# A change to a kernel

A Trainium2 kernel in raw Bass. Each change is traced through the code before it is run; then its result is given, and at the end why.

## The inputs

From the reference program:

~~~python
D_MODEL = 2048
BATCH = 1
SEQ = 256
DEPTH = 1
HEAD_DIM = 128
N_MIX_HEADS = D_MODEL // HEAD_DIM
NSA_HEADS = N_MIX_HEADS // 2
NSA_KV_GROUPS = 2
NSA_HPG = NSA_HEADS // NSA_KV_GROUPS
NSA_CMP_STRIDE = 16
NSA_CMP_LEN = 2 * NSA_CMP_STRIDE
NSA_SEL_BLOCK = 64
NSA_TOPN = 16
NSA_WINDOW = 512
NSA_FORCE_BONUS = 1.0e4
MOBA_HEADS = N_MIX_HEADS - NSA_HEADS
MOBA_BLOCK = 256
MOBA_TOPK = 3
Q_BLK = 64
MEM_LEN = 256
XA_HEADS = 4
XA_DIM = 128
PEER_HEADS = 8
PEER_NKEYS = 128
PEER_NEXPERTS = PEER_NKEYS * PEER_NKEYS
PEER_QDIM = 256
PEER_TOPK = 16
PEER_TOK_BLK = 128
DN_ALPHA = (2 * DEPTH) ** 0.25
DN_BETA = (8 * DEPTH) ** -0.25
LN_EPS = 1e-5
NSA_Q_COLS = NSA_HEADS * HEAD_DIM
NSA_KV_COLS = NSA_KV_GROUPS * HEAD_DIM
NSA_GATE_COLS = NSA_HEADS * 3
MOBA_COLS = MOBA_HEADS * HEAD_DIM
IN_SPLITS = [NSA_Q_COLS] + [NSA_KV_COLS] * 6 + [NSA_GATE_COLS] + [MOBA_COLS] * 3
IN_COLS = sum(IN_SPLITS)
kernel_name = 'nsa_moba_peer_deepnorm_hybrid'
def setup_inputs(seed: int = 0) -> dict:
    key = jax.random.key(seed)
    ks = jax.random.split(key, 24)
    nrm = lambda k, shape, s: jax.random.normal(k, shape, jnp.float32) * s
    L = DEPTH
    return {
        'x': nrm(ks[0], (BATCH, SEQ, D_MODEL), 1.0),
        'mem': nrm(ks[1], (BATCH, MEM_LEN, D_MODEL), 1.0),
        'w_in': nrm(ks[2], (L, D_MODEL, IN_COLS), D_MODEL ** -0.5),
        'cmp_pe_k': nrm(ks[3], (L, NSA_CMP_LEN, HEAD_DIM), 0.1),
        'cmp_w1_k': nrm(ks[4], (L, NSA_CMP_LEN, HEAD_DIM, HEAD_DIM), (NSA_CMP_LEN * HEAD_DIM) ** -0.5),
        'cmp_w2_k': nrm(ks[5], (L, HEAD_DIM, HEAD_DIM), HEAD_DIM ** -0.5),
        'cmp_pe_v': nrm(ks[6], (L, NSA_CMP_LEN, HEAD_DIM), 0.1),
        'cmp_w1_v': nrm(ks[7], (L, NSA_CMP_LEN, HEAD_DIM, HEAD_DIM), (NSA_CMP_LEN * HEAD_DIM) ** -0.5),
        'cmp_w2_v': nrm(ks[8], (L, HEAD_DIM, HEAD_DIM), HEAD_DIM ** -0.5),
        'w_out': nrm(ks[9], (L, NSA_Q_COLS + MOBA_COLS, D_MODEL), DN_BETA * (NSA_Q_COLS + MOBA_COLS) ** -0.5),
        'ln1_g': 1.0 + nrm(ks[10], (L, D_MODEL), 0.01),
        'ln1_b': nrm(ks[11], (L, D_MODEL), 0.01),
        'xa_wq': nrm(ks[12], (L, D_MODEL, XA_HEADS * XA_DIM), D_MODEL ** -0.5),
        'xa_wkv': nrm(ks[13], (L, D_MODEL, 2 * XA_HEADS * XA_DIM), D_MODEL ** -0.5),
        'xa_wo': nrm(ks[14], (L, XA_HEADS * XA_DIM, D_MODEL), DN_BETA * (XA_HEADS * XA_DIM) ** -0.5),
        'ln2_g': 1.0 + nrm(ks[15], (L, D_MODEL), 0.01),
        'ln2_b': nrm(ks[16], (L, D_MODEL), 0.01),
        'peer_wq': nrm(ks[17], (L, D_MODEL, PEER_HEADS * PEER_QDIM), D_MODEL ** -0.5),
        'peer_subkeys': nrm(ks[18], (L, PEER_HEADS, 2, PEER_NKEYS, PEER_QDIM // 2), (PEER_QDIM // 2) ** -0.5),
        'peer_u': nrm(ks[19], (L, PEER_NEXPERTS, D_MODEL), D_MODEL ** -0.5),
        'peer_v': nrm(ks[20], (L, PEER_NEXPERTS, D_MODEL), DN_BETA),
        'ln3_g': 1.0 + nrm(ks[21], (L, D_MODEL), 0.01),
        'ln3_b': nrm(ks[22], (L, D_MODEL), 0.01),
    }
def setup_inputs(seed=0):
    import zlib
    import numpy as np
    out = dict(_drawn_inputs(seed))
    spreads = {}
    factors = {'cmp_pe_k': 7.832, 'ln3_g': 5.529, 'ln3_b': 5.651}
    for name, (base, spread) in spreads.items():
        noise = np.random.default_rng([zlib.crc32(name.encode()), seed]).standard_normal(out[name].shape)
        drawn = base * np.exp(spread * noise) if base else spread * noise
        out[name] = __import__('jax').numpy.asarray(drawn.astype(out[name].dtype))
    for name, factor in factors.items():
        out[name] = (out[name] * factor).astype(out[name].dtype)
    return out
~~~

## The kernel

This version passes the check below. Parts that the changes do not touch are left out, as marked.

~~~python
from contextlib import ExitStack
import concourse.bass as bass
from concourse import mybir
F32 = mybir.dt.float32
F32R = mybir.dt.float32r
U32 = mybir.dt.uint32
ALU = mybir.AluOpType
ACT = mybir.ActivationFunctionType
AX_X = mybir.AxisListType.X
P = 128
T = 256
TT = T // P
D = 2048
KO = D // P
NQ = D // 512
HD = 128
NSA_H, MOBA_H, GROUPS = 8, 8, 2
CMP_STRIDE, CMP_LEN = 16, 32
N_CMP = T // CMP_STRIDE - 1
XA_H = 4
PEER_H, NKEYS, TOPK = 8, 128, 16
SCALE = float(HD) ** -0.5
ALPHA = 2.0 ** 0.25
# ... lines 24 to 40 left out
EARLY_G = 5
S_U0 = 97
S_V0 = S_U0 + 8 * EARLY_G
S_PEER = S_V0 + 8 * EARLY_G
GROUPS_P = 16
# ... lines 46 to 55 stand in the diff
GATHERS = PAIRS * NS // P
BUFS = 3
N_NQ, N_GATE, N_MQK, N_XK, N_XQ, N_PQ, N_U = 8, 16, 17, 33, 37, 41, 57
B_KS, B_KW, B_NQ, B_MQ = 0, 2, 4, 12
# ... lines 60 to 66 left out
DEEP = 3
QUAD = 4
STAGE_T = 16
SQ = STAGE_T // QUAD
N_STAGE = ND // STAGE_T
QUADS = ND // QUAD
# ... lines 73 to 79 stand in the diff
    def done(self, ins):
        ins.then_inc(self.sem, 1)
        self.n += 1
    def settle(self):
        self.eng.wait_ge(self.sem, self.n)
def build(nc, a):
    with ExitStack() as ctx:
        def sb(name, shape, dt=F32, c=ctx):
            return c.enter_context(nc.sbuf_tensor(name, shape, dt))
        def sem(name):
            return ctx.enter_context(nc.semaphore(name))
        bank = [ctx.enter_context(nc.psum_tensor(f"bank{i}", [P, 512], F32)) for i in range(8)]
        with ExitStack() as c0:
            ring_raw = sb("ring_raw", [P, R, 2048], c=c0)
            ring_hi = sb("ring_hi", [P, R, 2048], F32R, c0)
# ... lines 95 to 100 stand in the diff
        hrow = sb("hrow", [P, D])
        ident = sb("ident", [P, P])
        stats = sb("stats", [P, TT, NQ, 6])
        mv2 = sb("mv2", [P, TT, 2])
        rstd = sb("rstd", [P, TT])
        with ExitStack() as c0:
            act_raw = sb("act_raw", [P, KO, T], c=c0)
        with ExitStack() as c0:
            CW = T + 16
# ... lines 110 to 117 left out
        hres = sb("hres", [P, TT, D])
# ... lines 119 to 151 left out
            xm = sb("xm", [P, XA_H, 2], c=c1)
            xr = sb("xr", [P, XA_H, 2], c=c1)
        with ExitStack() as c2:
# ... lines 155 to 161 stand in the diff
        eidx = sb("eidx", [P, GATHERS], U32)
# ... lines 163 to 169 stand in the diff
            sif = sb("sif", [P, 16, TOPK], F32, c3)
            tv = sb("tv", [P, TT, PEER_H, TOPK], c=c3)
            tj = sb("tj", [P, PEER_H, TOPK], U32, c3)
            tji = sb("tji", [P, 2, PEER_H, TOPK], U32, c3)
            tjf = sb("tjf", [P, 2, PEER_H, TOPK], F32, c3)
            pick = sb("pick", [P, TT, 3, PEER_H, TOPK], c=c3)
            eixf = sb("eixf", [P, PAIRS], c=c3)
            eix = sb("eix", [P, PAIRS], U32, c3)
            gsum = sb("gsum", [P, TT, PEER_H], c=c3)
            subk = sb("subk", [P, 16, P], c=c3)
            sc = sb("sc", [P, 16, P], c=c3)
        with ExitStack() as c3:
# ... lines 182 to 195 stand in the diff
        hi_ready = sem("hi_ready")
        lo_ready = sem("lo_ready")
        slots_done = sem("slots_done")
        tb_out = sem("tb_out")
# ... lines 200 to 206 left out
        dve_nb = sem("dve_nb")
# ... lines 208 to 211 left out
        gb_landed = sem("gb_landed")
# ... lines 213 to 261 left out
        idx_out = sem("idx_out")
        oh1_ready = sem("oh1_ready")
        oh2_ready = sem("oh2_ready")
        g_mm = sem("g_mm")
# ... lines 266 to 274 stand in the diff
        eix_ready = sem("eix_ready")
        eidx_landed = sem("eidx_landed")
        gpair_landed = sem("gpair_landed")
        row_landed = [sem(f"row_landed{i}") for i in range(BUFS)]
        row_used = sem("row_used")
        wpair_gelu = sem("wpair_gelu")
# ... lines 281 to 287 stand in the diff
            for s in range(R):
                k = slice(4 * s, 4 * s + 4)
                sp.dma_start(act_raw[:, k, :], a["xT"][:, k, :]).then_inc(x_landed[s], 16)
                sp.dma_start(ring_raw[:, s, :], a["stream"][s]).then_inc(landed[s], 16)
            rounds = (S_U0 - R) // R
            with sp.Fori(0, rounds) as i:
                for r in range(R):
                    sp.wait_ge(lo_ready, i * R + (r + 1))
                    sp.dma_start(ring_raw[:, r, :], a["stream"][i * R + (R + r)]).then_inc(landed[r], 16)
            for s in range(R + rounds * R, S_U0):
                sp.wait_ge(lo_ready, s - R + 1)
                sp.dma_start(ring_raw[:, s % R, :], a["stream"][s]).then_inc(landed[s % R], 16)
            sp.wait_ge(lo_ready, S_U0)
            for x in range(RP):
# ... lines 302 to 311 stand in the diff
                sp.dma_start(a["out"].rearrange("(t p) d -> p t d", p=P)[:, :, cols], hres[:, :, cols]).then_inc(stored, 16)
            sp.wait_ge(stored, 16 * NQ)
        @block.gpsimd
        def _(pool):
            st = Steps(pool, pool_step)
            st.done(pool.memset(ident[:], 0.0))
# ... lines 318 to 355 left out
            for half in range(2):
                pool.dma_start(hrow[half * NS:(half + 1) * NS, :], hres[NS:P, 1, :]).then_inc(hrow_landed, 16)
            pool.wait_ge(eix_ready, 1)
            for half in range(2):
                pool.dma_start(eidx[half * NS:(half + 1) * NS, :],
                               eix[NS:P, half * GATHERS:(half + 1) * GATHERS]).then_inc(eidx_landed, 16)
            pool.wait_ge(eidx_landed, 32)
            for n in range(2 * GATHERS):
                if n >= BUFS:
                    pool.wait_ge(row_used, n - BUFS + 1)
                if n == BUFS:
                    pool.wait_ge(pick_ready, TT)
                    for half in range(2):
                        pool.dma_start(gpair[half * NS:(half + 1) * NS, :],
                                       pick[NS:P, 1, 2].rearrange("p h k -> p (h k)")[:, half * GATHERS:(half + 1) * GATHERS]
                                       ).then_inc(gpair_landed, 16)
# ... lines 372 to 382 stand in the diff
            ring = (ring_hi, ring_lo)
            act = (actT_hi, actT_lo)
            def block_slot(s, n, lap=None, fresh=None, tiles=(0, KO)):
                if tiles[0] == 0:
                    pe.wait_ge(lo_ready, s + 1 if lap is None else lap + (s + 1))
                for k in range(*tiles):
                    if fresh and k % 4 == 0:
                        pe.wait_ge(act_lo, fresh[k // 4])
                    for i, (w, x) in enumerate(PASSES):
                        last = pe.matmul(bank[n % 2][:, 0:T], ring[w][:, s % R, k * P:(k + 1) * P], act[x][:, k, :],
                                         start=(k == 0 and i == 0), stop=(k == KO - 1 and i == 2))
                if tiles[1] == KO:
                    last.then_inc(slots_done, 1)
            def row_slot(s, q, nq, outs, fresh=None):
# ... lines 397 to 400 left out
                for t in range(TT):
                    for j in range(4):
                        k = 4 * q + j
                        for n, (x, w) in enumerate(PASSES):
                            last = pe.matmul(outs[t][:, :], act[x][:, k, t * P:(t + 1) * P],
# ... lines 406 to 409 left out
            def pair(m):
                return bank[2 + 2 * (m % 2)], bank[3 + 2 * (m % 2)]
# ... lines 412 to 415 left out
            def compress(kv):
                out = bank[6 + kv]
                pe.wait_ge(blocks_lo, kv + 1)
                for half in range(2):
                    s = (S_W1K, S_W1V)[kv] + half
                    pe.wait_ge(lo_ready, s + 1)
                    for j in range(16):
# ... lines 423 to 426 left out
                        last = pe.matmul(out[:, 0:32], w[1], blocks_hl[:, l, 0, :], start=False, stop=(l == CMP_LEN - 1),
# ... lines 428 to 558 left out
            for h in range(XA_H):
# ... lines 560 to 562 left out
                for kb in range(2):
                    for t in range(TT):
                        c = kb * T + t * P
                        last = pe.transpose(bank[6 + h % 2][:, c:c + P], xp[:, h, t * T + kb * P:t * T + kb * P + P], ident[:])
# ... lines 567 to 570 left out
                for kb in range(2):
                    last = pe.matmul(bank[h % 2][:, 0:T], xv[:, kb, h * HD:(h + 1) * HD], xpT[:, h % 2, kb * T:(kb + 1) * T],
# ... lines 573 to 587 left out
            pe.wait_ge(tb_out, N_U)
            pe.wait_ge(dve_nb, 16)
            pe.wait_ge(subk_landed, 16)
            for t in range(TT):
                for b in range(16):
                    last = pe.matmul(bank[4 * t + b // 4][:, (b % 4) * P:(b % 4 + 1) * P], pq[:, b, t * P:(t + 1) * P],
                                     subk[:, b, :], start=True, stop=True)
                last.then_inc(key_psum, 1)
            pe.wait_ge(key_out, 4)
            pe.wait_ge(h2_ready, 8)
            def early_slot(k, tiles=(0, KO)):
                if tiles[0] == 0:
                    pe.wait_ge(tb_out, N_U + k - 1)
                    pe.wait_ge(x_part[k % RP], 16 * (k // RP + 1))
                for ko in range(*tiles):
# ... lines 603 to 609 stand in the diff
                pe.wait_ge(pick_ready, t + 1)
                for c in range(3):
                    last = pe.transpose(bank[2 + t][:, c * P:(c + 1) * P], pick[:, t, c].rearrange("p h k -> p (h k)"), ident[:])
                last.then_inc(idx_psum, 1)
            early_slot(CHOICE_S - 1)
            for n in range(QUADS):
                pe.wait_ge(oh1_ready, n + 1)
                pe.wait_ge(oh2_ready, n + 1)
                if n >= 4:
                    pe.wait_ge(g_out, n - 3)
                for j in range(QUAD):
                    last = pe.matmul(bank[4 + n % 4][:, j * P:(j + 1) * P], oh2[:, n % 2, j, :], oh1[:, n % 2, j, :],
                                     start=True, stop=True)
                last.then_inc(g_mm, 1)
# ... lines 624 to 681 stand in the diff
            def high(s, lap=None):
                r, laps = s % R, 16 * (s // R + 1)
                act.wait_ge(landed[r], laps if lap is None else lap * (16 // R) + laps)
                if lap is not None:
                    act.wait_ge(slots_done, lap + (s - AHEAD))
                elif s >= R:
                    act.wait_ge(slots_done, s - AHEAD)
                act.copy(ring_hi[:, r, :], ring_raw[:, r, :]).then_inc(hi_ready, 1)
# ... lines 690 to 692 left out
            def rows_out(s, m, dst):
                act.wait_ge(slots_done, s + 1)
                for t in range(TT):
                    act.copy(dst(t), bank[2 + 2 * (m % 2) + t][:, :]).then_inc(act_nb, 1)
            def block_out(s, n, dst, scale=None, lap=None):
                act.wait_ge(slots_done, s + 1 if lap is None else lap + (s + 1))
                if scale is None:
                    ins = act.copy(dst, bank[n % 2][:, 0:T])
                else:
                    ins = act.mul(dst, bank[n % 2][:, 0:T], scale)
# ... lines 703 to 826 left out
            for h in range(XA_H):
# ... lines 828 to 832 left out
                act.copy(actT_hi[:, h, :], bank[h % 2][:, 0:T]).then_inc(act_hi, 1)
# ... lines 834 to 837 left out
            for q in range(4):
                for t, n in ((0, P), (1, ND - P)):
                    act.wait_ge(ht_done, 8 + 2 * q + t + 1)
                    turned = bank[HT_BANKS[q % 2][t]][:].rearrange("p (k t) -> p k t", k=4)
                    act.copy(actT_hi[:, 4 * q:4 * q + 4, t * P:(t + 1) * P], turned).then_inc(act_hi, 1)
                    act.copy(h2T[:, 4 * q:4 * q + 4, t * P:t * P + n], turned[:, :, 0:n]).then_inc(h2_ready, 1)
# ... lines 844 to 846 left out
                block_out(S_PQ + b, N_PQ + b, pq[:, b, :])
            act.wait_ge(key_psum, 1)
# ... lines 849 to 855 stand in the diff
                if k == CHOICE_S - 4:
                    for t in (1, 0):
                        act.wait_ge(tv_ready, TT - t)
                        act.activation(pick[:, t, 2], tv[:, t], ACT.Exp).then_inc(te_done, 1)
                if k == CHOICE_S - 2:
                    for t in range(TT):
                        act.wait_ge(idx_psum, t + 1)
                        act.copy(idxT[:, :, t * P:(t + 1) * P],
                                 bank[2 + t][:, 0:384].rearrange("p (c t) -> p c t", c=3)).then_inc(idx_out, 1)
            for n in range(QUADS):
                sn, q4 = n // SQ, n % SQ
                b = sn % 2
                if q4 == 0 and sn >= 2:
                    act.wait_ge(stage_out[b], 16 * (sn // 2))
                act.wait_ge(g_mm, n + 1)
                act.copy(stage[:, b, :, q4 * QUAD:(q4 + 1) * QUAD],
# ... lines 872 to 905 stand in the diff
            st = Steps(dve, dve_step)
            def low(s, lap=None):
                r = s % R
                dve.wait_ge(hi_ready, s + 1 if lap is None else lap + (s + 1))
                dve.tensor_tensor(ring_lo[:, r, :], ring_raw[:, r, :], ring_hi[:, r, :].bitcast(F32),
                                  ALU.subtract).then_inc(lo_ready, 1)
# ... lines 912 to 923 left out
            def blocks_sum(kv):
                dve.wait_ge(const_landed, 32)
                for g in range(GROUPS):
                    src = cmpT[:, 2 * kv + g, 0:CW]
                    windows = bass.AP(src.tensor, src.offset, [src.ap[0], [1, CMP_LEN], [CMP_STRIDE, 16]])
                    ins = dve.tensor_tensor(blocks[:, :, 16 * g:16 * g + 16], windows,
# ... lines 930 to 1037 left out
            def add_rows(s, bank0, j, scale, nb, stat):
                for t in range(TT):
                    h = hres[:, t, j * 512:(j + 1) * 512]
                    dve.scalar_tensor_tensor(out=h, in0=h, scalar=scale, in1=bank[bank0 + t][:, :], op0=ALU.mult,
                                             op1=ALU.add).then_inc(dve_nb, 1)
                if stat:
                    dve.wait_ge(dve_nb, nb)
                    for t in range(TT):
                        st.done(dve.bn_stats(stats[:, t, j, :], hres[:, t, j * 512:(j + 1) * 512]))
            def norm(gains, n, meanwhile=()):
                spare = list(meanwhile)
                st.settle()
                for t in range(TT):
                    st.done(dve.bn_aggr(mv2[:, t, :], stats[:, t].rearrange("p j c -> p (j c)")))
                st.settle()
                st.done(dve.tensor_scalar(rstd[:], mv2[:, :, 1], EPS, None, ALU.add))
                st.settle()
                dve.reciprocal(rstd[:], rstd[:]).then_inc(var_ready, 1)
                if spare:
                    spare.pop(0)()
                dve.wait_ge(gb_landed, 32 * n)
                for j in range(NQ + 1):
                    if j == 1:
                        dve.wait_ge(rstd_ready, n)
                    marked = st.n
                    if j < NQ:
                        c = slice(j * 512, (j + 1) * 512)
                        for t in range(TT):
                            st.done(dve.scalar_tensor_tensor(out=hres[:, t, c], in0=hres[:, t, c], scalar=mv2[:, t, 0:1],
                                                             in1=gains[:, 0, c], op0=ALU.subtract, op1=ALU.mult))
                    if j:
                        c = slice((j - 1) * 512, j * 512)
                        dve.wait_ge(dve_step, marked)
                        for t in range(TT):
                            dve.scalar_tensor_tensor(out=hres[:, t, c], in0=hres[:, t, c], scalar=rstd[:, t:t + 1],
# ... lines 1073 to 1078 stand in the diff
                    if hi_first == A_XO:
                        dve.wait_ge(h2_ready, 2 * kq + t + 1)
                    sl = (slice(None), slice(4 * kq, 4 * kq + 4), slice(t * P, (t + 1) * P))
# ... lines 1082 to 1146 left out
            for t in (1, 0):
# ... lines 1148 to 1168 left out
                count = iota_row[:, 0:TOPK].unsqueeze(1).unsqueeze(1).broadcast_to(SQUARES)
# ... lines 1170 to 1185 left out
            for t in range(TT):
                st.done(dve.tensor_reduce(gsum[:, t], pick[:, t, 2], AX_X, ALU.add))
            st.settle()
            st.done(dve.reciprocal(gsum[:], gsum[:]))
# ... lines 1190 to 1197 stand in the diff
                    dve.wait_ge(hrow_landed, 32)
                if n == GATHERS:
                    dve.wait_ge(wpair_gelu, 1)
                    dve.wait_ge(gpair_landed, 32)
                    dve.tensor_tensor(wpair[:], wpair[:], gpair[:], ALU.mult).then_inc(wpair_ready, 1)
                    dve.wait_ge(wpair_ready, 1)
                    dve.wait_ge(row_used, GATHERS)
                dve.wait_ge(row_landed[b], 16 * (n // BUFS + 1))
                if n < GATHERS:
                    ins = dve.scalar_tensor_tensor(out=rows[:, b, :], in0=rows[:, b, :], scalar=1.0, in1=hrow[:], op0=ALU.mult,
                                                   op1=ALU.mult, accum_out=apair[:, k:k + 1])
                elif n == GATHERS:
                    ins = dve.tensor_scalar(hrow[:], rows[:, b, :], wpair[:, k:k + 1], None, ALU.mult)
                else:
                    dve.wait_ge(row_used, n)
                    ins = dve.scalar_tensor_tensor(out=hrow[:], in0=rows[:, b, :], scalar=wpair[:, k:k + 1], in1=hrow[:],
# ... lines 1214 to 1216 left out
            def gathers(upto):
                nonlocal seen
                while seen < min(upto, 2 * GATHERS):
                    gathered(seen)
                    seen += 1
            dve.wait_ge(idx_out, 2)
            for n in range(QUADS):
                if n >= 2:
                    dve.wait_ge(g_mm, n - 1)
                for j in range(QUAD):
                    tok = n * QUAD + j
                    ins = dve.tensor_scalar(oh1[:, n % 2, j, :], iota_row[:], idxT[:, 0, tok:tok + 1], idxT[:, 2, tok:tok + 1],
                                            ALU.is_equal, ALU.mult)
                ins.then_inc(oh1_ready, 1)
                dve.tensor_tensor(oh2[:, n % 2], iota_row[:].unsqueeze(1).broadcast_to([P, QUAD, P]),
# ... lines 1232 to 1288 stand in the diff
        g = h // (NSA_H // GROUPS)
        units.append((B_NQ + h, B_KS + g, h, g * HD))
        units.append((B_NQ + h, B_KW + g, h, 256 + g * HD))
        units.append((B_MQ + 2 * h, B_MQ + 2 * h + 1, NSA_H + h, 512 + h * HD))
    return units
def lay_out(x):
# ... lines 1295 to 1305 left out
    stream = np.zeros((N_SLOTS, P, 2048), np.float32)
# ... lines 1307 to 1315 left out
    stream[S_XK:S_XV] = columns(f["xa_wkv"][0][:, 0:512])
    stream[S_XV:S_XQ] = rows(f["xa_wkv"][0][:, 512:1024])
    stream[S_XQ:S_XO] = columns(f["xa_wq"][0])
    stream[S_XO:S_PQ] = rows(f["xa_wo"][0])
    stream[S_PQ:S_U0] = columns(f["peer_wq"][0])
# ... lines 1321 to 1327 stand in the diff
    pe = np.ascontiguousarray(np.stack([f["cmp_pe_k"][0].T, f["cmp_pe_v"][0].T], axis=1))
    turned = lambda z: np.ascontiguousarray(z[0].T.reshape(KO, P, T).transpose(1, 0, 2))
    return {
        "stream": stream,
# ... lines 1332 to 1351 left out
~~~

## The check

Each version is built for the chip and then run in the instruction-level simulator with its race detector on. The run must end, and the outputs must be finite and agree with the reference within bounds. A version can fail by a data race, a semaphore race, a deadlock, NaN or inf, wrong values, a read of memory that it has not written, or a refusal by the build. The simulator fills memory that was never written with NaN and refuses most reads of bytes that still belong to an earlier tile.

## Change 1, to the kernel above

~~~diff
--- before.py
+++ after.py
@@ -46,10 +46,12 @@
 LATE_G = GROUPS_P - EARLY_G
 PER_G = 16
 N_SLOTS = S_PEER + LATE_G * PER_G
-N_EXPERT = N_SLOTS - S_U0
+N_EARLY = 8 * EARLY_G
 R = 4
 AHEAD = R - 1
 RP = 8
+RV = 4
+RH = 3
 ND = 192
 NS = T - ND
 PAIRS = PEER_H * TOPK
@@ -73,7 +75,9 @@
 WHILE_LOADING = 4
 CHOICE_S = 8 * EARLY_G - QUADS // 4 - WHILE_LOADING
 GELU_G = 8
+GELU_I = 4
 IN_G, IN_LOADING, IN_V0, IN_LATE = 6, 6, 16, 10
+IN_LATE_U = 7
 class Steps:
     def __init__(self, eng, sem):
         self.eng, self.sem, self.n = eng, sem, 0
@@ -95,6 +99,11 @@
             ring_lo = sb("ring_lo", [P, R, 2048], F32R, c0)
             actT_hi = sb("actT_hi", [P, KO, T], F32R, c0)
             actT_lo = sb("actT_lo", [P, KO, T], F32R, c0)
+        with ExitStack() as c0:
+            sb("below_split", [P, RV, 2048], c=c0)
+            split_a = sb("split_a", [P, RH - 1, 2, 2048], F32R, c0)
+            late_raw = sb("late_raw", [P, RP - RV, 2048], c=c0)
+            gb3 = sb("gb3", [P, 2, D], c=c0)
         experts = sb("experts", [P, RP, 2048])
         early = sb("early", [P, 32, T])
         rows = sb("rows", [P, BUFS, D])
@@ -155,7 +164,7 @@
             pq = sb("pq", [P, 16, T], c=c2)
         with ExitStack() as c2:
             stage = sb("stage", [P, 2, P, STAGE_T], c=c2)
-        gb3 = sb("gb3", [P, 2, D])
+        split_b = sb("split_b", [P, 2, 2048], F32R)
         h2T = sb("h2T", [P, KO, ND])
         idxT = sb("idxT", [P, 3, T])
         iota_row = sb("iota_row", [P, P])
@@ -163,7 +172,7 @@
         gpair = sb("gpair", [P, GATHERS])
         apair = sb("apair", [P, GATHERS])
         wpair = sb("wpair", [P, GATHERS])
-        sel = sb("sel", [P, P])
+        fold = sb("fold", [P, NS + P])
         with ExitStack() as c3:
             sv = sb("sv", [P, 16, TOPK], c=c3)
             si = sb("si", [P, 16, TOPK], U32, c3)
@@ -182,14 +191,30 @@
             oh1 = sb("oh1", [P, 2, QUAD, P], c=c3)
             oh2 = sb("oh2", [P, 2, QUAD, P], c=c3)
         with ExitStack() as c3:
-            accT = sb("accT", [P, KO, ND], c=c3)
-            wE = sb("wE", [P, 8, ND], c=c3)
+            w_split = sb("w_split", [P, 8, 2 * ND], F32R, c3)
+            wt = sb("wt", [P, 2, ND], c=c3)
+            accC = sb("accC", [P, D], c=c3)
             gbuf = sb("gbuf", [P, 2, N_STAGE, 4, STAGE_T], F32, c3)
             ga = sb("ga", [P, 2, ND], c=c3)
         SQUARES = [P, PEER_H, TOPK, TOPK]
         def early_chunk(k):
             flat = early[:].rearrange("p c t -> p (c t)")
             return flat[:, k * ND:(k + 1) * ND]
+        def raw_slot(n):
+            if n < N_EARLY:
+                return experts[:, n % RP, :], x_part[n % RP], n // RP + 1
+            if n < 2 * N_EARLY:
+                m = n - N_EARLY
+                return experts[:, m % RV, :], x_part[m % RV], N_EARLY // RP + m // RV + 1
+            k = n - 2 * N_EARLY
+            if k % RP < RV:
+                return experts[:, k % RP, :], x_part[k % RP], N_EARLY // RP + N_EARLY // RV + k // RP + 1
+            return late_raw[:, k % RP - RV, :], late_part[k % RP - RV], k // RP + 1
+        def v_slot(m):
+            return N_EARLY + m if m < N_EARLY else 2 * N_EARLY + PER_G * ((m - N_EARLY) // 8) + 8 + (m - N_EARLY) % 8
+        def v_split(m):
+            slot = split_b[:] if m % RH == 0 else split_a[:, m % RH - 1]
+            return slot[:, 0, :], slot[:, 1, :]
         cand = pq[:, 0:8, :].rearrange("p h (i j) -> p h i j", i=TOPK)
         hot = pq[:, 8:16, :].rearrange("p h (i j) -> p h i j", i=TOPK)
         landed = [sem(f"landed{r}") for r in range(R)]
@@ -266,9 +291,17 @@
         g_out = sem("g_out")
         stage_out = [sem(f"stage_out{i}") for i in range(2)]
         g_landed = [sem(f"g_landed{i}") for i in range(2)]
+        wt_ready = sem("wt_ready")
+        w_hi = sem("w_hi")
         w_ready = sem("w_ready")
+        late_part = [sem(f"late_part{i}") for i in range(RP - RV)]
+        v_hi = sem("v_hi")
+        v_lo = sem("v_lo")
+        v_used = sem("v_used")
+        v_bank = sem("v_bank")
+        c_out = sem("c_out")
         x_part = [sem(f"x_part{i}") for i in range(RP)]
-        x_done = sem("x_done")
+        u_done = sem("u_done")
         v_out = sem("v_out")
         h2_ready = sem("h2_ready")
         hrow_landed = sem("hrow_landed")
@@ -281,7 +314,7 @@
         wpair_ready = sem("wpair_ready")
         back_ready = sem("back_ready")
         stored = sem("stored")
-        gdram = nc.dram_tensor("gate_matrix", (P, N_STAGE, P, STAGE_T), F32, kind="Internal").ap()
+        gdram = nc.dram_tensor("gate_matrix", (P, P // 4, N_STAGE, 4 * STAGE_T), F32, kind="Internal").ap()
         block = ctx.enter_context(nc.Block())
         @block.sync
         def _(sp):
@@ -302,10 +335,22 @@
                 if x == R:
                     sp.wait_ge(slots_done, S_U0)
                 sp.dma_start(experts[:, x, :], a["stream"][S_U0 + x]).then_inc(x_part[x], 16)
-            with sp.Fori(0, N_EXPERT // RP - 1) as i:
-                for x in range(RP):
-                    sp.wait_ge(x_done, i * RP + (x + 1))
-                    sp.dma_start(experts[:, x, :], a["stream"][i * RP + (S_U0 + RP + x)]).then_inc(x_part[x], 16)
+            for n in range(RP, N_SLOTS - S_U0):
+                m, k = n - N_EARLY, n - 2 * N_EARLY
+                if m < RV:
+                    sp.wait_ge(u_done, n - RP + 1 if m < 0 else N_EARLY - RP + RV * (RP // RV - 2) + m + 1)
+                elif k < RV:
+                    sp.wait_ge(v_lo, m - RV + 1)
+                elif k < RP:
+                    sp.wait_ge(wt_ready, N_EARLY)
+                else:
+                    g, i = (k - RP) // PER_G, (k - RP) % PER_G
+                    if i < 8:
+                        sp.wait_ge(u_done, N_EARLY + 8 * g + i + 1)
+                    else:
+                        sp.wait_ge(v_lo, N_EARLY + 8 * g + i - 8 + 1)
+                tile, landing, _ = raw_slot(n)
+                sp.dma_start(tile, a["stream"][S_U0 + n]).then_inc(landing, 16)
             for j in range(NQ):
                 sp.wait_ge(ln_ready, 16 + 2 * (j + 1))
                 cols = slice(j * 512, (j + 1) * 512)
@@ -372,11 +417,9 @@
                 table, k = (a["peer_u"], n) if n < GATHERS else (a["peer_v"], n - GATHERS)
                 pool.indirect_dma_start(rows[:, n % BUFS, :], None, table,
                                         bass.IndirectOffsetOnAxis(ap=eidx[:, k:k + 1], axis=0)).then_inc(row_landed[n % BUFS], 16)
-                if n == GATHERS:
-                    for b in range(2):
-                        pool.wait_ge(stage_out[b], 16 * (N_STAGE // 2))
-                    for j, name in enumerate(("ln3_g", "ln3_b")):
-                        pool.dma_start(gb3[:, j, :], a[name].partition_broadcast(P)).then_inc(gb_landed, 16)
+            pool.wait_ge(row_used, 2 * GATHERS)
+            for j, name in enumerate(("ln3_g", "ln3_b")):
+                pool.dma_start(gb3[:, j, :], a[name].partition_broadcast(P)).then_inc(gb_landed, 16)
         @block.tensor
         def _(pe):
             PASSES = ((0, 0), (0, 1), (1, 0))
@@ -603,7 +646,7 @@
                     last = pe.matmul(bank[(N_U + k) % 2][:, 0:ND], experts[:, k % RP, ko * P:(ko + 1) * P], h2T[:, ko, :],
                                      start=(ko == 0), stop=(ko == KO - 1))
                 if tiles[1] == KO:
-                    last.then_inc(x_done, 1)
+                    last.then_inc(u_done, 1)
             for k in range(CHOICE_S - 1):
                 early_slot(k)
             for t in range(TT):
@@ -624,58 +667,70 @@
                 early_slot(CHOICE_S + n // 4, (4 * (n % 4), 4 * (n % 4) + 4))
             for k in range(8 * EARLY_G - WHILE_LOADING, 8 * EARLY_G):
                 early_slot(k)
-            def back(j):
-                pe.wait_ge(v_out, 2 * (NQ * (GROUPS_P - 1) + j + 1))
+            def split_products(c, hi, lo, banks, first, final):
+                both, small = banks
+                pe.matmul(both[:, :], w_split[:, c, 0:P], hi, start=first, stop=False, skip_group_check=True)
+                pe.matmul(both[:, :], w_split[:, c, 2 * P:3 * P], hi, start=False, stop=False, skip_group_check=True)
+                pe.matmul(small[:, :], w_split[:, c, P:2 * P], hi, start=first, stop=False, skip_group_check=True)
+                pe.matmul(both[:, :], w_split[:, c, 0:P], lo, start=False, stop=final, skip_group_check=True)
+                return pe.matmul(small[0:ND - P, :], w_split[:, c, P:ND], lo, start=False, stop=final, skip_group_check=True)
+            pe.wait_ge(idx_out, 2)
+            for c in range(N_EARLY):
+                pe.wait_ge(w_ready, c + 1)
+                pe.wait_ge(v_lo, c + 1)
+                hi, lo = v_split(c)
+                final = c == N_EARLY - 1
+                for j in V0_LAST if final else V0_FIRST:
+                    if c == 0 and j == 1:
+                        pe.wait_ge(g_out, QUADS)
+                    if c == 0 and j == 3:
+                        pe.wait_ge(tb_out, N_U + N_EARLY)
+                    cols = slice(j * 512, (j + 1) * 512)
+                    last = split_products(c % 8, hi[:, cols], lo[:, cols], [bank[b] for b in V0_BANKS[j]], c == 0, final)
+                    if final and j != V0_LAST[-1]:
+                        last.then_inc(v_bank, 1)
+                last.then_inc(v_used, 1)
+            def folded(j):
+                pe.wait_ge(v_out, 4 + 2 * (NQ * (LATE_G - 1) + j + 1))
                 if j >= 2:
-                    pe.wait_ge(dve_nb, 16 + 2 * (j - 1))
-                out = [bank[b] for b in ((6, 7) if j % 2 == 0 else (0, 1))]
-                for d in range(4):
-                    pe.transpose(out[0][:, d * P:(d + 1) * P], accT[:, 4 * j + d, 0:P], ident[:])
-                pe.matmul(out[1][:, :], sel[:], hrow[:, j * 512:(j + 1) * 512], start=True, stop=False, skip_group_check=True)
-                for d in range(4):
-                    last = pe.matmul(out[1][0:ND - P, d * P:(d + 1) * P], accT[:, 4 * j + d, P:ND], ident[:], start=False,
-                                     stop=True, skip_group_check=True)
-                last.then_inc(back_ready, 1)
-            def weigh_experts(g, x0, lap, per, last_group=False):
+                    pe.wait_ge(dve_nb, 16 + j - 1)
+                cols = slice(j * 512, (j + 1) * 512)
+                pe.matmul(bank[6 + j % 2][:, :], fold[:, 0:P], accC[:, cols], start=True, stop=False)
+                pe.matmul(bank[6 + j % 2][:, :], fold[:, NS:NS + P], hrow[:, cols], start=False, stop=True).then_inc(back_ready, 1)
+            for g in range(LATE_G):
+                for i in range(8):
+                    c = N_EARLY + 8 * g + i
+                    tile, landing, count = raw_slot(2 * N_EARLY + PER_G * g + i)
+                    if c == N_EARLY:
+                        pe.wait_ge(v_out, 1)
+                        pe.wait_ge(c_out, 1)
+                    else:
+                        pe.wait_ge(tb_out, N_U + c - 1)
+                    pe.wait_ge(landing, 16 * count)
+                    for ko in range(KO):
+                        last = pe.matmul(bank[(N_U + c) % 2][:, 0:ND], tile[:, ko * P:(ko + 1) * P], h2T[:, ko, :],
+                                         start=(ko == 0), stop=(ko == KO - 1))
+                    last.then_inc(u_done, 1)
+                if g == 0:
+                    pe.wait_ge(c_out, NQ)
                 for j in range(NQ):
-                    outs = pair(j)
-                    if lap:
-                        pe.wait_ge(v_out, g * 8 + (2 * (NQ * lap + j) - 2))
-                    elif j >= 2:
-                        pe.wait_ge(v_out, g * 8 + (2 * j - 2))
+                    pe.wait_ge(v_out, 4 + max(0, 2 * (NQ * g + j - 1)))
                     for half in range(2):
-                        x = x0 + 2 * j + half
-                        pe.wait_ge(x_part[x % RP], g * (16 * per // RP) + 16 * (x // RP + 1))
+                        m = N_EARLY + 8 * g + 2 * j + half
+                        pe.wait_ge(v_lo, m + 1)
+                        hi, lo = v_split(m)
                         for c4 in range(4):
                             c = 4 * half + c4
                             if j == 0:
-                                pe.wait_ge(w_ready, g * 8 + (8 * lap + c + 1))
-                            for d in range(4):
-                                last = pe.matmul(outs[d // 2][:, (d % 2) * ND:(d % 2 + 1) * ND],
-                                                 experts[:, x % RP, c4 * 512 + d * P:c4 * 512 + (d + 1) * P], wE[:, c, :],
-                                                 start=(c == 0 and d % 2 == 0), stop=(c == 7), skip_group_check=True)
-                        last.then_inc(x_done, 1)
-                    if last_group and j:
+                                pe.wait_ge(w_ready, N_EARLY + 8 * g + c + 1)
+                            cols = slice(c4 * 512, (c4 + 1) * 512)
+                            last = split_products(c, hi[:, cols], lo[:, cols], pair(j), c == 0, c == 7)
+                        last.then_inc(v_used, 1)
+                    if g == LATE_G - 1 and j:
                         if j == 1:
                             pe.wait_ge(row_used, 2 * GATHERS)
-                        back(j - 1)
-            weigh_experts(0, 8 * EARLY_G, 0, 8)
-            with pe.Fori(0, EARLY_G - 1) as g:
-                weigh_experts(g, 8 * (EARLY_G + 1), 1, 8)
-            def late_group(g, last_group):
-                for c in range(8):
-                    x = 16 * EARLY_G + c
-                    pe.wait_ge(tb_out, g * 8 + (N_U + 8 * EARLY_G + c - 1))
-                    pe.wait_ge(x_part[x % RP], g * (16 * PER_G // RP) + 16 * (x // RP + 1))
-                    for ko in range(KO):
-                        last = pe.matmul(bank[(N_U + c) % 2][:, 0:ND], experts[:, x % RP, ko * P:(ko + 1) * P], h2T[:, ko, :],
-                                         start=(ko == 0), stop=(ko == KO - 1))
-                    last.then_inc(x_done, 1)
-                weigh_experts(g, 16 * EARLY_G + 8, EARLY_G, PER_G, last_group)
-            with pe.Fori(0, LATE_G - 1) as g:
-                late_group(g, False)
-            late_group(LATE_G - 1, True)
-            back(NQ - 1)
+                        folded(j - 1)
+            folded(NQ - 1)
         @block.scalar
         def _(act):
             st = Steps(act, act_step)
@@ -849,7 +904,7 @@
             for i in range(4):
                 act.copy(sc[:, 4 * i:4 * i + 4, :].rearrange("p b k -> p (b k)"), bank[i][:, :]).then_inc(key_out, 1)
             def early_activation(k):
-                act.wait_ge(x_done, k + 1)
+                act.wait_ge(u_done, k + 1)
                 act.activation(early_chunk(k), bank[(N_U + k) % 2][:, 0:ND], ACT.Gelu_apprx_tanh).then_inc(tb_out, 1)
             for k in range(CHOICE_S):
                 early_activation(k)
@@ -872,34 +927,69 @@
                          bank[4 + n % 4][:].rearrange("p (t k) -> p k t", t=QUAD)).then_inc(g_out, 1)
                 if q4 == SQ - 1:
                     act.wait_ge(g_out, n + 1)
-                    act.dma_start(gdram[:, sn], stage[:, b]).then_inc(stage_out[b], 16)
+                    act.dma_start(gdram[:, :, sn, :], stage[:, b].rearrange("p (q c) t -> p q (c t)", c=4)).then_inc(stage_out[b], 16)
                 if n % 4 == 3:
                     early_activation(CHOICE_S + n // 4)
-            def load_gates(g, b):
-                if g:
-                    act.wait_ge(w_ready, 8 * (g - 1) + 4 * b + 4)
-                act.dma_start(gbuf[:, b], gdram[:, :, 8 * g + 4 * b:8 * g + 4 * b + 4, :]).then_inc(g_landed[b], 16)
-            early_activation(8 * EARLY_G - WHILE_LOADING)
+            def load_gates(q):
+                if q >= 2:
+                    act.wait_ge(wt_ready, 4 * (q - 1))
+                act.dma_start(gbuf[:, q % 2].rearrange("p s c t -> p (s c t)"),
+                              gdram[:, q].rearrange("p s c -> p (s c)")).then_inc(g_landed[q % 2], 16)
+            def v_high(m):
+                tile, landing, count = raw_slot(v_slot(m))
+                act.wait_ge(landing, 16 * count)
+                if m >= RH:
+                    act.wait_ge(v_used, m - RH + 1)
+                elif m:
+                    act.wait_ge(u_done, N_EARLY - 4 + 2 * m)
+                act.copy(v_split(m)[0], tile).then_inc(v_hi, 1)
+            def w_high(c):
+                act.wait_ge(wt_ready, c + 1)
+                if c >= 8:
+                    act.wait_ge(v_used, c - 7 if c < N_EARLY else c - c % 8)
+                act.copy(w_split[:, c % 8, 0:ND], wt[:, c % 2, :]).then_inc(w_hi, 1)
+                if c % 4 == 3 and c // 4 + 2 < 4 * 8:
+                    load_gates(c // 4 + 2)
+            early_activation(N_EARLY - WHILE_LOADING)
             for b in range(2):
                 act.wait_ge(stage_out[b], 16 * (N_STAGE // 2))
-            for b in range(2):
-                load_gates(0, b)
-            for k in range(8 * EARLY_G - WHILE_LOADING + 1, 8 * EARLY_G):
+            for q in range(2):
+                load_gates(q)
+            v_high(0)
+            for k in range(N_EARLY - WHILE_LOADING + 1, N_EARLY):
                 early_activation(k)
-            for g in range(1, EARLY_G + 1):
-                for b in range(2):
-                    load_gates(g, b)
+                if k >= N_EARLY - 2:
+                    v_high(k - (N_EARLY - 2) + 1)
+            w_high(0)
+            w_high(1)
+            for m in range(N_EARLY):
+                if m + 2 < N_EARLY:
+                    w_high(m + 2)
+                if m + RH < N_EARLY:
+                    v_high(m + RH)
+            for n, j in enumerate(V0_LAST):
+                if n < NQ - 1:
+                    act.wait_ge(v_bank, n + 1)
+                else:
+                    act.wait_ge(v_used, N_EARLY)
+                act.copy(accC[:, j * 512:(j + 1) * 512], bank[V0_BANKS[j][1]][:, :]).then_inc(c_out, 1)
             for g in range(EARLY_G, GROUPS_P):
-                for c in range(8):
-                    act.wait_ge(x_done, 16 * g + c + 1)
-                    act.wait_ge(w_ready, 8 * g + c - 1)
-                    act.activation(ga[:, c % 2, :], bank[(N_U + c) % 2][:, 0:ND], ACT.Gelu_apprx_tanh).then_inc(tb_out, 1)
-                    if c % 4 == 3 and c > 4 and g + 1 < GROUPS_P:
-                        for b in range(2):
-                            load_gates(g + 1, b)
-                if g == GELU_G:
-                    act.wait_ge(row_used, GATHERS)
-                    act.activation(wpair[:], apair[:], ACT.Gelu_apprx_tanh).then_inc(wpair_gelu, 1)
+                for i in range(8):
+                    c = 8 * g + i
+                    act.wait_ge(u_done, c + 1)
+                    act.wait_ge(wt_ready, c - 1)
+                    act.activation(ga[:, i % 2, :], bank[(N_U + i) % 2][:, 0:ND], ACT.Gelu_apprx_tanh).then_inc(tb_out, 1)
+                    if i:
+                        w_high(c - 1)
+                    if 3 <= i < 3 + RH:
+                        v_high(8 * g + i - 3)
+                w_high(8 * g + 7)
+                for i in range(8):
+                    if i + RH < 8:
+                        v_high(8 * g + i + RH)
+                    if g == GELU_G and i == GELU_I:
+                        act.wait_ge(row_used, GATHERS)
+                        act.activation(wpair[:], apair[:], ACT.Gelu_apprx_tanh).then_inc(wpair_gelu, 1)
             deviation(3)
         @block.vector
         def _(dve):
@@ -1073,6 +1163,13 @@
                                                      in1=gains[:, 1, c], op0=ALU.mult, op1=ALU.add).then_inc(ln_ready, 1)
                     if spare and j == 2:
                         spare.pop(0)()
+            def add_folded(j):
+                h = hres[:, 1, j * 512:(j + 1) * 512]
+                dve.wait_ge(back_ready, j + 1)
+                dve.scalar_tensor_tensor(out=h, in0=h, scalar=ALPHA, in1=bank[6 + j % 2][:, :], op0=ALU.mult,
+                                         op1=ALU.add).then_inc(dve_nb, 1)
+                dve.wait_ge(dve_nb, 16 + j + 1)
+                st.done(dve.bn_stats(stats[:, 1, j, :], h))
             def residual_low(kq, hi_first):
                 for t in range(TT):
                     dve.wait_ge(act_hi, hi_first + 2 * kq + t + 1)
@@ -1190,8 +1287,9 @@
             st.settle()
             for t in range(TT):
                 dve.tensor_tensor(pick[:, t, 2], pick[:, t, 2], spread(gsum[:, t]), ALU.mult).then_inc(pick_ready, 1)
-            st.done(dve.memset(sel[:, 0:NS], 0.0))
-            st.done(dve.tensor_tensor(sel[:, NS:P], ident[:, 0:NS], ident[:, NS:P], ALU.add))
+            st.done(dve.memset(fold[:, NS:P], 0.0))
+            for c in (0, P):
+                st.done(dve.tensor_tensor(fold[:, c:c + NS], ident[:, 0:NS], ident[:, NS:P], ALU.add))
             def gathered(n):
                 b, k = n % BUFS, n % GATHERS
                 if n == 0:
@@ -1232,57 +1330,90 @@
                                   idxT[:, 1, n * QUAD:(n + 1) * QUAD].unsqueeze(2).broadcast_to([P, QUAD, P]),
                                   ALU.is_equal).then_inc(oh2_ready, 1)
                 gathers(IN_G * (n + 1) // QUADS)
+            def v_low(m):
+                hi, lo = v_split(m)
+                dve.wait_ge(v_hi, m + 1)
+                dve.tensor_tensor(lo, raw_slot(v_slot(m))[0], hi.bitcast(F32), ALU.subtract).then_inc(v_lo, 1)
+            def gated(src, c):
+                if c % 4 == 0:
+                    dve.wait_ge(g_landed[c // 4 % 2], 16 * (c // 8 + 1))
+                if c >= 2:
+                    dve.wait_ge(w_ready, c - 1)
+                staged = lambda ap: ap.rearrange("p (s t) -> p s t", s=N_STAGE)
+                dve.tensor_tensor(staged(wt[:, c % 2, :]), staged(src), gbuf[:, c // 4 % 2, :, c % 4, :],
+                                  ALU.mult).then_inc(wt_ready, 1)
+            def w_low(c):
+                dve.wait_ge(w_hi, c + 1)
+                w, whole = w_split[:, c % 8, :], wt[:, c % 2, :]
+                dve.tensor_tensor(w[:, ND:2 * P], whole[:, P:ND], w[:, P:ND].bitcast(F32), ALU.subtract)
+                dve.tensor_tensor(w[:, 2 * P:3 * P], whole[:, 0:P], w[:, 0:P].bitcast(F32), ALU.subtract).then_inc(w_ready, 1)
+            def gather_experts(g, j):
+                cols = slice(j * 512, (j + 1) * 512)
+                outs = (2 + 2 * (j % 2), 3 + 2 * (j % 2))
+                dve.wait_ge(v_used, 8 * g + 2 * j + 2)
+                dve.wait_ge(v_out, 4 + max(0, 2 * (NQ * (g - EARLY_G - 1) + j + 1)))
+                dve.tensor_tensor(hres[:, 0, cols], hres[:, 0, cols], bank[outs[0]][:, :], ALU.add).then_inc(v_out, 1)
+                dve.tensor_tensor(accC[:, cols], accC[:, cols], bank[outs[1]][:, :], ALU.add).then_inc(v_out, 1)
+            gathers(IN_G + IN_LOADING // 2)
+            v_low(0)
             gathers(IN_G + IN_LOADING)
-            def gated(src, g, c):
-                if c % 4 == 0:
-                    dve.wait_ge(g_landed[c // 4], 16 * (g + 1))
-                staged = lambda ap: ap.rearrange("p (s t) -> p s t", s=N_STAGE)
-                dve.tensor_tensor(staged(wE[:, c, :]), staged(src), gbuf[:, c // 4, :, c % 4, :], ALU.mult).then_inc(w_ready, 1)
-            def gather_experts(g, j, x):
-                dve.wait_ge(x_done, x + 1)
-                if g:
-                    dve.wait_ge(v_out, 2 * (NQ * (g - 1) + j + 1))
-                for i in range(2):
-                    src = bank[2 + 2 * (j % 2) + i][:, 0:2 * ND]
-                    dst = accT[:, 4 * j + 2 * i:4 * j + 2 * i + 2, :].rearrange("p d t -> p (d t)")
-                    ins = dve.tensor_tensor(dst, dst, src, ALU.add) if g else dve.tensor_copy(dst, src)
-                    ins.then_inc(v_out, 1)
-            for g in range(EARLY_G):
-                for j in range(8):
-                    x = 8 * EARLY_G + 8 * g + j
-                    if j == 0:
-                        if g == 0:
-                            for c in range(4):
-                                gated(early_chunk(c), 0, c)
-                        dve.wait_ge(tb_out, N_U + 8 * (g + 1))
-                        if g:
-                            dve.wait_ge(x_done, x)
-                        for c in range(4, 8):
-                            gated(early_chunk(8 * g + c), g, c)
-                    if j == 7 and g + 1 < EARLY_G:
-                        dve.wait_ge(x_done, x)
-                        dve.wait_ge(tb_out, N_U + 8 * (g + 2))
-                        for c in range(4):
-                            gated(early_chunk(8 * (g + 1) + c), g + 1, c)
-                    if j % 2:
-                        gather_experts(g, j // 2, x)
-                    gathers(IN_G + IN_LOADING + IN_V0 * (8 * g + j + 1) // (8 * EARLY_G))
+            v_low(1)
+            for c in range(2):
+                dve.wait_ge(tb_out, N_U + c + 1)
+                gated(early_chunk(c), c)
+            v_low(2)
+            for c in range(2):
+                w_low(c)
+            for m in range(N_EARLY):
+                c = m + 2
+                if c < N_EARLY:
+                    dve.wait_ge(tb_out, N_U + c + 1)
+                    gated(early_chunk(c), c)
+                    w_low(c)
+                if RH <= c + 1 < N_EARLY:
+                    v_low(c + 1)
+                gathers(IN_G + IN_LOADING + IN_V0 * (m + 1) // N_EARLY)
+            for n, j in enumerate(V0_LAST):
+                if n < NQ - 1:
+                    dve.wait_ge(v_bank, n + 1)
+                else:
+                    dve.wait_ge(v_used, N_EARLY)
+                h = hres[:, 0, j * 512:(j + 1) * 512]
+                dve.scalar_tensor_tensor(out=h, in0=h, scalar=ALPHA, in1=bank[V0_BANKS[j][0]][:, :], op0=ALU.mult,
+                                         op1=ALU.add).then_inc(v_out, 1)
+            dve.wait_ge(c_out, NQ)
             for g in range(EARLY_G, GROUPS_P):
                 before = IN_G + IN_LOADING + IN_V0 + IN_LATE * (g - EARLY_G)
-                for c in range(8):
-                    dve.wait_ge(tb_out, N_U + 8 * g + c + 1)
-                    gated(ga[:, c % 2, :], g, c)
-                    gathers(before + IN_LATE * (c + 1) // PER_G)
-                for j in range(NQ):
-                    gather_experts(g, j, 16 * g + 8 + 2 * j + 1)
-                    if g == GROUPS_P - 1 and j:
-                        dve.wait_ge(back_ready, j)
-                        add_rows(0, 0 if j % 2 == 0 else 6, j - 1, ALPHA, 16 + 2 * j, True)
-                    gathers(before + IN_LATE * (8 + 2 * (j + 1)) // PER_G)
-            dve.wait_ge(back_ready, NQ)
-            add_rows(0, 0, NQ - 1, ALPHA, 16 + 2 * NQ, True)
+                last_group = g == GROUPS_P - 1
+                for i in range(8):
+                    c = 8 * g + i
+                    dve.wait_ge(tb_out, N_U + c + 1)
+                    gated(ga[:, i % 2, :], c)
+                    if i:
+                        w_low(c - 1)
+                    if 4 <= i < 4 + RH:
+                        v_low(8 * g + i - 4)
+                    gathers(before + IN_LATE_U * (i + 1) // 8)
+                w_low(8 * g + 7)
+                for i in range(8):
+                    if i % 2:
+                        j = i // 2
+                        gather_experts(g, j)
+                        if last_group:
+                            dve.wait_ge(v_out, 4 + 2 * (NQ * (LATE_G - 1) + j) + 1)
+                            st.done(dve.bn_stats(stats[:, 0, j, :], hres[:, 0, j * 512:(j + 1) * 512]))
+                            if j:
+                                add_folded(j - 1)
+                    if i + RH < 8:
+                        v_low(8 * g + i + RH)
+                    gathers(before + IN_LATE_U + (IN_LATE - IN_LATE_U) * (i + 1) // 8)
+            add_folded(NQ - 1)
+            norm(gb3, 3)
             norm(gb3, 3)
 HT_BANKS = ((6, 7), (2, 3))
+V0_BANKS = ((2, 3), (4, 5), (6, 7), (0, 1))
+V0_FIRST = (0, 1, 2, 3)
+V0_LAST = (3, 0, 1, 2)
 def causal_units():
     units = []
     for h in range(NSA_H):
@@ -1321,7 +1452,7 @@
     u = f["peer_u"][0].reshape(GROUPS_P, 8, P, KO, P).transpose(0, 1, 4, 3, 2).reshape(GROUPS_P, 8, P, 2048)
     v = f["peer_v"][0].reshape(GROUPS_P, 2, 4, P, NQ, 512).transpose(0, 4, 1, 3, 2, 5).reshape(GROUPS_P, 8, P, 2048)
     stream[S_U0:S_V0] = u[:EARLY_G].reshape(-1, P, 2048)
-    stream[S_V0:S_PEER] = v[:EARLY_G].reshape(-1, P, 2048)
+    stream[S_V0:S_PEER] = f["peer_v"][0].reshape(P, P, D)[:N_EARLY]
     peer = stream[S_PEER:].reshape(LATE_G, PER_G, P, 2048)
     peer[:, 0:8] = u[EARLY_G:]
     peer[:, 8:16] = v[EARLY_G:]
~~~

### Trace

1. Inventory, in the diff's order.
   - Constants: `N_EARLY` = 40, `RV` = 4, `RH` = 3, new `GELU_I` and `IN_LATE_U`.
   - Buffers: an overlay of `below_split`, `split_a`, `late_raw`, `gb3` at the ring's address; `split_b` where `gb3` was; `fold` replaces `sel`; `w_split`, `wt`, `accC` replace `accT`, `wE`.
   - Helpers `raw_slot`, `v_slot`, `v_split`; new semaphores; `x_done` becomes `u_done`; `gdram` reshaped.
   - SP: an unrolled expert load. Pool: `gb3` loads after all gathers.
   - PE: hi/lo products into banks 0 to 7, then `folded`.
   - ACT: `v_high`, `w_high`, `accC` copies.
   - DVE: `add_folded`, `fold`, `v_low`, `w_low`, `gated`, new group loops, and a tail holding one added `norm(gb3, 3)` above an unchanged one.
   - Host: V rows of the first 40 chunks are laid out plainly.

2. Overlay. The scope stack puts `experts` (64 KiB) over `below_split` (32) and `split_a` (2*2*8 = 32), `early` (32) over `late_raw` (32), and `rows` (24) over `gb3` (16). Can `v_high(1)` overwrite U tiles still in use? It writes the first 8 KiB of the 16 KiB of experts slots 4 and 5, whose last U tiles are 36 and 37. It waits for `N_EARLY - 4 + 2 * m` = 38 on `u_done`. `v_high(2)` waits for 40, covering tiles 38 and 39. `late_raw` is loaded after `wt_ready` 40, when every `early_chunk` has been read. `gb3` is loaded after `row_used` 128. Each overlay is guarded.

3. SP load loop. n = 8 waits `u_done` 1; n = 39 waits 32. n = 40 gives m = 0 and waits 40-8+0+1 = 33, freeing slot 0 of tile 32. m = 4 waits `v_lo` 1 and m = 39 waits 36. k = 0 (m = 40) waits `v_lo` 37, the last user of slot 0 being m = 36. k = 8 waits `u_done` 41, so U tile 40 has been read; k = 16 has g = 0, i = 8 and waits `v_lo` 41. Tile k = 8 was V chunk 40, in slot 0, so k = 16 may replace it. The counts for slot 0 are 5 early U landings, 10 early V landings, then one per late trip, which `raw_slot` states.

4. Early V loop, looking for a cycle. PE c = 0 needs `w_ready` 1 and `v_lo` 1. ACT runs `v_high(0)`, then `v_high(1)` and `v_high(2)` beside activations 38 and 39, then `w_high(0)`. DVE runs `v_low(0)`, `v_low(1)`, gates c = 0 and 1, `v_low(2)`, then `w_low(0)`. All of those needs are met by earlier work. At m = 10, ACT's `w_high(12)` needs `wt_ready` 13 and `v_used` 5; DVE's gate 12 needs `w_ready` 11, already posted. `v_high(13)` needs `v_used` 11, which PE posts from operands already present. At m = 39 neither engine adds an operand and PE ends at `v_used` 40. No cycle is met.

5. PSUM hand-over. On the last c, the order is 3, 0, 1, 2, with `v_bank` 1, 2, 3 and then `v_used` 40. DVE reads the first bank of each pair, ACT the second. Late chunk 40 uses bank (57+40)%2 = 1 after `v_out` 1 and `c_out` 1; chunk 41 uses bank 0. Group 0's `pair(0)` is banks 2 and 3 after `c_out` 4 and `v_out` 4. Starting bank 0 at c = 0, j = 3 waits `tb_out` 97, the last early activation. These close.

6. Split algebra. Columns 0:128 and 128:192 of `w_split` are high parts, 192:256 the low part of tokens 128 to 191, 256:384 the low part of tokens 0 to 127. `both` collects hi*hi, lo*hi and hi*lo. `small` holds tokens 128 to 191 in partitions 0 to 63 and the low-weight term in 64 to 127. `fold[:, 0:P]` sums these two halves into output rows 0 to 63; `fold[:, NS:NS+P]` has 64 zero columns, then the same sum for rows 64 to 127 from `hrow`. Sound.

7. Late groups. For g = 5, i = 0, ACT waits `u_done` 41 and `wt_ready` 39, then fills `ga`; DVE gates c = 40. `w_high(40)` waits `v_used` 40. For g = 15, `before` is 28 + 100 = 128, so all gathers are issued by then and `row_used` 128 is reachable at j = 1. `add_folded(j)` waits `back_ready` j+1 and PE's `folded(j)` waits `dve_nb` 16 + j - 1 only from j = 2. No cycle.

8. The tail of DVE. After `add_folded(NQ - 1)` the code reads `norm(gb3, 3)` twice in a row. The first call settles, forms `rstd`, raises `var_ready`, waits `rstd_ready` 3 from the single `deviation(3)`, and raises `ln_ready` from 16 to 24. SP waits `ln_ready` for 18, 20, 22, 24 and starts four DMAs that read `hres[:, :, cols]`, all sized for the first call.

9. Is anything placed between those reads and the second call? The second call does `st.settle()`, two `bn_aggr`, the add, the reciprocal, and `dve.wait_ge(gb_landed, 96)`, met already. It then writes `hres[:, t, 0:512]` in the subtract-multiply. DVE never waits on `stored`; only SP does. The Trainium skill's DMA page says only the full completion semaphore shows that the transfer is finished, so the write of columns 0:512 and SP's read of the same bytes are unordered. The column block 1536:2048 is worse: its DMA starts only at `ln_ready` 24, as the second call begins.

10. Values of the second call: `rstd_ready` is already 3, so its scaling takes an unrooted reciprocal of the old variance and normalises data already normalised. Those results are wrong as well, but they reach `out` only through the race. No extra wait hangs: `ln_ready` running to 32 meets no reader, and the surplus `var_ready` has no waiter.

11. Forecast: earlier hand-overs traced above are ordered, and nothing found stops the run or the build. The duplicated `norm(gb3, 3)` rewrites `hres` while SP's output DMAs read it, on every schedule without a guarding wait, so the race detector should report it before any comparison of values. Wrong values rank second.

Verdict before the run: it fails with a data race (chance of passing: 3 in 100).

### Result

The version deadlocked.

~~~text
DeadlockException: Deadlock detected!
simulate(): machine quiescent with 16 timeline(s) still parked — deadlock:
  Core 0: PE waits for DVE, DVE waits for ACT, ACT waits for PE.
  The program has branches, so an instruction said to be still to come may never run.
  Core 0: PE is stuck at I-8772 (Matmult, kernel.py:672): w_ready (Sem184) is 71 and must be >= 72. DVE I-15329 (TensorTensor, kernel.py:1349) would add 1, but comes 5 instructions after I-15321, where DVE is stuck; 56 more instructions would add to it.
  Core 0: DVE is stuck at I-15321 (EventSemaphore, just before kernel.py:1300): wpair_gelu (Sem213) is 0 and must be >= 1. ACT I-12702 (Activation, kernel.py:992) would add 1, but comes 7 instructions after I-12691, where ACT is stuck.
  Core 0: ACT is stuck at I-12691 (TensorCopy, kernel.py:945): v_used (Sem191) is 65 and must be >= 66. PE I-8776 (Matmult, kernel.py:676) woul
~~~

## Trying a fix

In group 8, DVE's `gathers` at i = 7 reaches 58 + 7 = 65, so `gathered(64)` waits for `wpair_gelu` 1 before `w_low(71)`, which would post `w_ready` 72. ACT posts `wpair_gelu` at `i == GELU_I`, behind `v_high(68)`, which waits for `v_used` 66. PE posts that after chunk 65, whose products need `w_ready` 72. The message, cut in its ACT line, shows these three waits. The added `GELU_I = 4` sets this off. The activation must stand before `v_high(68)`: at 0 it follows `v_high(67)`, which needs only `v_used` 65, hence `w_ready` 68. Lowering `IN_LATE_U` would shift gathers in other groups. Steps 8 to 10 rightly found a second fault, the duplicated `norm(gb3, 3)`, which the deadlock hid; one call goes.

~~~diff
--- before.py
+++ after.py
@@ -76,5 +76,5 @@
 CHOICE_S = 8 * EARLY_G - QUADS // 4 - WHILE_LOADING
 GELU_G = 8
-GELU_I = 4
+GELU_I = 0
 IN_G, IN_LOADING, IN_V0, IN_LATE = 6, 6, 16, 10
 IN_LATE_U = 7
@@ -1410,5 +1410,4 @@
             add_folded(NQ - 1)
             norm(gb3, 3)
-            norm(gb3, 3)
 HT_BANKS = ((6, 7), (2, 3))
 V0_BANKS = ((2, 3), (4, 5), (6, 7), (0, 1))
~~~

`v_used` 65 is reachable with DVE held at `gathered(64)`: `w_ready` 68 and `v_lo` 65 come before that wait, and `row_used` 64 is complete at i = 6. ACT then posts `wpair_gelu`, and all three engines continue. One `norm(gb3, 3)` leaves `hres` untouched during the output DMAs. The risk is a later race or value fault in code that the first run never reached; the recounted late hand-overs make that unlikely. Chance of passing: 88 in 100.

The patched version passed the check.

The run confirms that both edits together end in a pass; it was not run on a chip, and no run tested the `norm` hunk alone. The patch cures the stop and gives up no part of the change but the doubled `norm(gb3, 3)`. "must stand before" `v_high(68)` holds only with DVE's order kept. "leaves `hres` untouched" is false: later column blocks are still written during earlier stores. That `row_used` 64 completes at i = 6 rests on left-out lines.

## Why change 1 failed

The rule comes from the code: each engine runs its queue in order, and each of the three waits needs an increment queued behind another's wait. Before the change, ACT's Gelu stood after a loop of activations that needed `x_done` of U tiles and `w_ready`, with no wait for `x_done` of a V tile of its own group among them. The change put `v_high`, with its `v_used` waits, ahead of it. It also moved DVE's `gathered(64)`, through `IN_LATE_U = 7`, from the loop over `NQ`, where the group's last `w_ready` was already posted, to a place ahead of `w_low(71)`. Semaphore waits in this cycle would hang a chip too (not run).

The trace in hindsight. Step 7 went wrong. It ran g = 5 and g = 15 and wrote "No cycle", without running g = 8, the one group singled out by `if g == GELU_G and i == GELU_I:`. Setting `before` = 58 against `if n == GATHERS:` shows DVE stopping at i = 7 of its first loop, while ACT still has `v_high` calls that wait on PE ahead of the Gelu.

Step 11's "nothing found stops the run" and its forecast of a race report fall with that: the doubled `norm(gb3, 3)` comes after the deadlock and was not reached. Steps 8 to 10 describe a second fault that the printed code supports, since nothing orders DVE's rewrite of `hres` after SP's reads, but no run shows it. The patched version does not have it.

To carry over. When an increment sits at one special iteration of one engine's loop, run that very iteration on every engine and compare where the waiter meets the wait with what stands queued ahead of the increment. A late fault that looks certain ranks behind any stop that comes before it.
